# A change to a kernel

A Trainium2 kernel in Tile. Each change is traced through the code before it is run; then its result is given, and at the end why.

## The inputs

From the reference program:

~~~python
D_MODEL = 2048
BATCH = 1
SEQ = 512
DEPTH = 1
D_M = D_MODEL
N_M_HEADS = 8
M_V_DIM = D_M // N_M_HEADS
M_QK_DIM = M_V_DIM // 2
D_QK = N_M_HEADS * M_QK_DIM
D_G = D_MODEL
N_G_HEADS = 8
G_DIM = D_G // N_G_HEADS
D_MIX = D_M + D_G
CHUNK = 128
CONV_W = 4
EPS = 1e-6
COL_SIZES = (D_QK, D_QK, D_M, D_M, D_M, N_M_HEADS, N_M_HEADS, D_G, D_G, D_G)
D_IN = sum(COL_SIZES)
_first_inputs = first_inputs
_narrow_inputs = first_inputs
DEPTH_2 = 2
N_META = 16
D_MIX_2 = D_MODEL
CONV_W_2 = D_MIX_2 // 4
CONV_K = 31
HEAD_DIM = 64
N_HEADS = (D_MIX_2 // 2) // HEAD_DIM
N_KV = 4
GROUP = N_HEADS // N_KV
ATT_W = N_HEADS * HEAD_DIM
KV_W = N_KV * HEAD_DIM
WINDOW = 128
BLOCK = 128
ROT_DIM = HEAD_DIM // 4
ROPE_THETA = 500000.0
LRU_W = D_MIX_2 // 4
LRU_HEADS = 8
LRU_HEAD_DIM = LRU_W // LRU_HEADS
LRU_CONV_K = 4
LRU_C = 8.0
IN_WIDTHS = (CONV_W_2, CONV_W_2, CONV_W_2,
             ATT_W, KV_W, KV_W, ATT_W,
             LRU_W, LRU_W)
IN_TOTAL = sum(IN_WIDTHS)
LN_EPS = 1e-5
def setup_inputs(seed=0):
    out = dict(first_inputs(seed))
    for name, value in second_inputs(seed + 1).items():
        if name != "x":
            out[name + "_2"] = value
    return out
def setup_inputs(seed=0):
    import zlib
    import numpy as np
    out = dict(_drawn_inputs(seed))
    spreads = {}
    factors = {'ln_in_g_2': 2.855,
     'conv_dw_b_2': 8.0,
     'conv_ln_g_2': 52.567,
     'conv_ln_b_2': 53.044,
     'conv_pw_b_2': 38.531,
     'attn_sinks_2': 47.819,
     'lru_conv_b_2': 7.919,
     'lru_ba_2': 196.26,
     'lru_bx_2': 64.0,
     'ln_in_b_2': 3.76}
    for name, (base, spread) in spreads.items():
        noise = np.random.default_rng([zlib.crc32(name.encode()), seed]).standard_normal(out[name].shape)
        drawn = base * np.exp(spread * noise) if base else spread * noise
        out[name] = __import__('jax').numpy.asarray(drawn.astype(out[name].dtype))
    for name, factor in factors.items():
        out[name] = (out[name] * factor).astype(out[name].dtype)
    return out
~~~

## The kernel

This version passes the check below. Parts that the changes do not touch are left out, as marked.

~~~python
import numpy as np
from contextlib import ExitStack
import concourse.bass as bass
import concourse.tile as tile
from concourse import mybir
from concourse._compat import with_exitstack
from concourse.masks import make_identity
F32 = mybir.dt.float32
F32R = mybir.dt.float32r
I32 = mybir.dt.int32
BF16 = mybir.dt.bfloat16
AF = mybir.ActivationFunctionType
ALU = mybir.AluOpType
AX = mybir.AxisListType
PSUM = bass.MemoryType.PSUM
DRAM = bass.MemoryType.DRAM
P = 128
D = 2048
KT = D // P
S = 512
NCH = S // P
NH = 8
NEG = -1e30
META = 16
L2 = S + META
SLOT = L2 + 2
HALF = L2 // 2
PO = 512 - HALF
NSLOT = 64
ADD, SUB, MUL, MAXOP, MINOP = ALU.add, ALU.subtract, ALU.mult, ALU.max, ALU.min
class Ctx:
    pass
def copy_hi_lo(nc, hi, lo, src):
    a = nc.scalar.copy(hi, src)
    b = nc.vector.tensor_tensor(lo, src, hi.bitcast(F32), op=SUB)
    return a, b
def rsqrt_newton(nc, y, x, tmp, seed):
    nc.vector.tensor_scalar(seed, x.bitcast(I32), -0.5, 1597463007.0, MUL, ADD)
    cur = seed.bitcast(F32)
    for _ in range(3):
        nc.vector.scalar_tensor_tensor(tmp, cur, -0.5, cur, MUL, MUL)
        nc.vector.tensor_tensor(tmp, tmp, x, op=MUL)
        nc.vector.scalar_tensor_tensor(y, tmp, 1.5, cur, ADD, MUL)
        cur = y
def log1p_of_unit(nc, out, e, pool, shape, tag):
    d = pool.tile(shape, F32, tag=tag, name="l1d")
    t = pool.tile(shape, F32, tag=tag, name="l1t")
    nc.vector.tensor_scalar(d, e, 2.0, None, ADD)
    nc.vector.reciprocal(d, d)
    nc.vector.tensor_tensor(t, e, d, op=MUL)
    nc.vector.tensor_tensor(d, t, t, op=MUL)
    nc.vector.tensor_scalar(out, d, 2.0 / 15.0, 2.0 / 13.0, MUL, ADD)
    for n in (11, 9, 7, 5, 3, 1):
        nc.vector.tensor_tensor(out, out, d, op=MUL)
        nc.vector.tensor_scalar(out, out, 2.0 / n, None, ADD)
    nc.vector.tensor_tensor(out, out, t, op=MUL)
class Net:
    def __init__(self, ctx, tc, a):
        self.ctx, self.tc, self.nc, self.a = ctx, tc, tc.nc, a
        nc = self.nc
        self.share, self.turn = False, 0
        self.params, self.raw = {}, [None] * KT
        pool = lambda name, bufs, **k: ctx.enter_context(tc.tile_pool(name=name, bufs=bufs, **k))
        self.const = pool("const", 1)
        self.big = pool("big", NSLOT)
        self.wraw = pool("wraw", 3)
        self.whi = pool("whi", 2)
        self.wlo = pool("wlo", 2)
        self.tiny = pool("tiny", 2)
        self.pacc = pool("pacc", 2, space=PSUM)
        self.psm = pool("psm", 4, space=PSUM)
        self.dram = pool("dram", 1, space=DRAM)
        self.ident = self.const.tile([P, P], F32, name="ident")
        make_identity(nc, self.ident)
        self.ones = self.const.tile([P, P], F32, name="ones")
        nc.vector.memset(self.ones, 1.0)
    def slot(self, n=L2, dt=F32, name="slot"):
        return self.big.tile([P, n], dt, tag="big", name=name)
    def acc(self):
        return self.pacc.tile([P, 1024], F32, tag="acc", name="acc")
    def bank(self, name="sm"):
        return self.psm.tile([P, 512], F32, tag="sm", name=name)
    def after(self, ins, other):
        self.tc.add_manual_dep(ins.ins, other.ins.name, mybir.DependencyInfo(mybir.DependencyClass.NoSync, mybir.DependencyReason.DATA),
                               reason="slots in order")
    def weights(self, view):
        nc = self.nc
        views = view if isinstance(view, list) else [view]
        shape = [P] + [len(views)] * (len(views) > 1) + list(views[0].shape[1:])
        raw = self.wraw.tile(shape, F32, tag="raw", name="raw")
        for i, v in enumerate(views):
            nc.sync.dma_start(raw[:, i] if len(views) > 1 else raw, v)
        hi = self.whi.tile(shape, F32R, tag="hi", name="whi")
        lo = self.wlo.tile(shape, F32R, tag="lo", name="wlo")
        nc.scalar.copy(hi, raw)
        self.turn = (self.turn + 1) % 2
        eng = nc.gpsimd if self.share and self.turn else nc.vector
        eng.tensor_tensor(lo, raw, hi.bitcast(F32), op=SUB)
        return hi, lo
    def mm3(self, outs, wh, wl, xh, xl, first, last):
        mm = self.nc.tensor.matmul
        for o, s in outs:
            mm(o, wh, xh[:, s], start=first, stop=False)
        for o, s in outs:
            mm(o, wh, xl[:, s], start=False, stop=False)
        for o, s in outs:
            mm(o, wl, xh[:, s], start=False, stop=last)
    def stack(self, name, parts, pool=None, rows=None):
        nc = self.nc
        n = sum(int(np.prod(p.shape)) // P for p in parts)
        if rows is None:
            rows = self.const.tile([P, P], F32, tag="stackrows", name=name + "_rows")
        at = 0
        for p in parts:
            k = int(np.prod(p.shape)) // P
            src = p
            if len(p.shape) == 2:
                src = p.rearrange("a b -> (a b)")
            nc.gpsimd.dma_start(rows[at:at + k, :], src.rearrange("(k p) -> k p", p=P))
            at += k
        ps = self.bank()
        nc.tensor.transpose(ps[:, :n], rows[:n, :], self.ident[:n, :n])
        out = (pool or self.const).tile([P, n], F32, name=name)
        nc.vector.tensor_copy(out, ps[:, :n])
        return out
    def bcast_rows(self, cols, n, ps):
        for c in range(n):
            self.nc.tensor.matmul(ps[:, c * P:(c + 1) * P], cols[:, c:c + 1].to_broadcast([P, P]), self.ident,
                                  start=True, stop=True)
        return ps[:, :n * P]
    def block1(self):
        nc, a, tc = self.nc, self.a, self.tc
        with ExitStack() as ctx:
            pool = lambda name, bufs, **k: ctx.enter_context(tc.tile_pool(name=name, bufs=bufs, **k))
# ... lines 135 to 138 left out
            self.xT = self.dram.tile([KT, P, S], F32, name="xT")
# ... lines 140 to 147 left out
            self.cb = self.const.tile([P, KT], F32, name="cb")
            nc.vector.tensor_scalar(self.cb, cb, 0.5, None, MUL)
            self.mw4 = self.const.tile([P, KT], F32, name="mw4")
# ... lines 151 to 156 left out
    def load_x(self):
        nc, a = self.nc, self.a
        x = a["x"].rearrange("o t d -> (o t) d")
        ss = self.cst1.tile([P, NCH, 4], F32, name="ss")
# ... lines 161 to 168 left out
        for j in range(4):
            xt = [xts[j, c] for c in range(NCH)]
            for c, t in enumerate(xt):
                junk = self.w2k.tile([P, S], F32, tag="w2k", name="junk")
# ... lines 173 to 188 left out
        self.ss = ss
    def norm_x(self):
        nc = self.nc
        ms = self.cst1.tile([P, NCH], F32, name="ms")
        nc.vector.tensor_reduce(ms, self.ss, AX.X, ADD)
        nc.vector.tensor_scalar(ms, ms, 1.0 / D, 1e-6, MUL, ADD)
        r, tmp, seed = (self.cst1.tile([P, NCH], dt, name=n) for n, dt in (("r", F32), ("rt", F32), ("ri", I32)))
# ... lines 196 to 198 left out
        for k in range(KT):
            xs = self.w2k.tile([P, S], F32, tag="w2k", name="xs")
# ... lines 201 to 204 left out
    def proj1(self, col):
        w = self.a["w_in"][:, col:col + 256].rearrange("(k p) c -> p k c", p=P)
        ps = self.acc()
        for kc in range(KT // 4):
            wh, wl = self.ahead.pop(0) if self.ahead else self.weights(w[:, kc * 4:kc * 4 + 4, :])
            for k4 in range(4):
                k = kc * 4 + k4
                for j in range(2):
                    self.mm3([(ps[:, j * S:(j + 1) * S], slice(0, S))], wh[:, k4, j * P:(j + 1) * P],
                             wl[:, k4, j * P:(j + 1) * P], self.Xh[k], self.Xl[k], k == 0, k == KT - 1)
        return ps
    def proj1_tok(self, col):
        mm = self.nc.tensor.matmul
        w = self.a["w_in"][:, col:col + 256].rearrange("(k p) c -> p k c", p=P)
        ps = self.acc()
# ... lines 220 to 231 left out
    def gates1(self):
        nc, a, c1 = self.nc, self.a, self.cst1
        G = 40
        raw = self.wraw.tile([P, KT, G], F32, tag="raw", name="graw")
        nc.gpsimd.memset(raw, 0.0)
        w = a["w_in"].rearrange("(k p) c -> p k c", p=P)
        for at, col in ((0, 8192), (32, 8200)):
            nc.gpsimd.dma_start(raw[:, :, at:at + NH], w[:, :, col:col + NH])
        wh = self.whi.tile([P, KT, G], F32R, tag="hi", name="ghi")
        wl = self.wlo.tile([P, KT, G], F32R, tag="lo", name="glo")
        copy_hi_lo(nc, wh, wl, raw)
        ps = self.bank("gps")
        for k in range(KT):
            self.mm3([(ps[:G, :], slice(0, S))], wh[:, k, :], wl[:, k, :], self.Xh[k], self.Xl[k], k == 0, k == KT - 1)
        bi = c1.tile([NH, 1], F32, name="bi")
        bf = c1.tile([NH, 1], F32, name="bf")
        nc.gpsimd.dma_start(bi, a["b_igate"].rearrange("(h o) -> h o", o=1))
        nc.gpsimd.dma_start(bf, a["b_fgate"].rearrange("(h o) -> h o", o=1))
        tmp = lambda n: self.w2k.tile([NH, S], F32, tag="w2k", name=n)
# ... lines 251 to 256 left out
        nc.scalar.activation(e, e, AF.Exp, scale=-1.0)
# ... lines 258 to 260 left out
        one = self.ones[:NH, 0:1]
# ... lines 262 to 264 left out
        self.Mrow = c1.tile([NH, S], F32, name="Mrow")
        m = c1.tile([NH, NCH + 1], F32, name="m")
        nc.vector.memset(m, 0.0)
        sf = c1.tile([NH, NCH], F32, name="sf")
        for c in range(NCH):
            s = slice(c * P, (c + 1) * P)
            L = slice((c + 1) * P - 1, (c + 1) * P)
# ... lines 272 to 281 left out
        ps = self.bank("g4ps")
# ... lines 283 to 285 left out
        self.ga = c1.tile([P, NCH, NH], F32, name="ga")
        nc.vector.tensor_copy(self.ga, pv[:, :, 0:NH])
        self.gx = c1.tile([P, 3, NCH, NH], F32, name="gx")
        for i in range(3):
            nc.scalar.activation(self.gx[:, i], pv[:, :, 32 * (i + 1):32 * (i + 1) + NH], AF.Exp)
        dg = c1.tile([NH, NH, NCH], F32, name="dg")
        nc.vector.tensor_tensor(dg, sf[:, None, :].to_broadcast([NH, NH, NCH]),
                                self.ident[:NH, :NH, None].to_broadcast([NH, NH, NCH]), op=MUL)
        ps = self.bank("sfps")
        nc.tensor.matmul(ps[:, :NH * NCH], self.ones[:NH, :], dg.rearrange("p h c -> p (h c)"), start=True, stop=True)
        self.sfb = c1.tile([P, NH, NCH], F32, name="sfb")
        nc.vector.tensor_copy(self.sfb.rearrange("p h c -> p (h c)"), ps[:, :NH * NCH])
        self.negI = c1.tile([NH, NH], F32, name="negI")
        nc.vector.tensor_scalar(self.negI, self.ident[:NH, :NH], -1.0, None, MUL)
        self.cmask = c1.tile([P, P], F32, name="cmask")
# ... lines 301 to 303 left out
    def conv_silu(self, ps, ch, scale, rb=None):
        nc = self.nc
        if rb is not None:
            t = self.w2k.tile([P, S], F32, tag="w2k", name="psr")
# ... lines 308 to 310 left out
        acc = self.w2k.tile([P, S], F32, tag="w2k", name="cacc")
# ... lines 312 to 321 left out
    def mlstm_all(self):
        nc = self.nc
        for pair in range(NH // 2):
# ... lines 325 to 332 left out
            for j in range(2):
                h = pair * 2 + j
                vps = self.proj1_tok(2048 + h * 256)
                va = self.w4k.tile([P, NCH, 257], F32, tag="w4k", name="va")
# ... lines 337 to 345 left out
                for i in range(2):
                    z = zps[:, i * S:(i + 1) * S]
                    th = self.w2k.tile([P, S], F32, tag="w2k", name="thz")
# ... lines 349 to 353 left out
    def mlstm_head(self, h, q, k, va, y):
        nc = self.nc
        mm = nc.tensor.matmul
        w2k = lambda n: self.w2k.tile([P, S], F32, tag="w2k", name=n)
# ... lines 358 to 363 left out
        E = w2k("E")
# ... lines 365 to 372 left out
        kw = self.sm1.tile([P, NCH - 1, P], F32, tag="kw", name="kw", bufs=1)
        for c in range(NCH - 1):
            nc.scalar.activation(kw[:, c], kps[:, C4[c]], AF.Copy, scale=self.gx[:, 2, c, h:h + 1])
        num = self.w4k.tile([P, NCH, 257], F32, tag="w4k", name="num")
        C = None
        for c in range(NCH):
# ... lines 379 to 382 left out
            else:
                ips = self.bank("ips")
                mm(ips[:, :257], q[:, C4[c]], C, start=True, stop=True)
                t2 = self.sm1.tile([P, 257], F32, tag="t2", name="t2")
                nc.scalar.activation(t2, ips[:, :257], AF.Copy, scale=self.gx[:, 0, c, h:h + 1])
                nc.vector.tensor_tensor(num[:, c], nps[:, :257], t2, op=ADD)
            if c < NCH - 1:
                dps = self.bank("dps")
                mm(dps[:, :257], kw[:, c], va[:, c], start=True, stop=True)
                Cn = self.sm1.tile([P, 257], F32, tag="C", name="C")
# ... lines 393 to 396 left out
                C = Cn
        t4 = lambda n, dt=F32: self.tiny.tile([P, NCH], dt, tag=n, name=n)
# ... lines 399 to 403 left out
        for c in range(NCH):
            junk = self.sm1.tile([P, 256], BF16, tag="junk", name="junk", bufs=1)
# ... lines 406 to 417 left out
    def sgu_all(self):
        nc, a = self.nc, self.a
        mm = nc.tensor.matmul
        for h in range(NH):
            ws = self.sm1.tile([P, P], F32, tag="ws", name="ws", bufs=1)
# ... lines 423 to 427 left out
            wsT = self.sm1.tile([P, P], F32, tag="wsT", name="wsT", bufs=1)
            nc.vector.tensor_scalar(wsT, wps[:, :P], 0.5, None, MUL)
            mm(wps[:, P:2 * P], self.ones, wsT, start=True, stop=True)
            bs = self.sm1.tile([P, P], F32, tag="bs", name="bs", bufs=1)
            nc.gpsimd.dma_start(bs, a["b_spatial"][h:h + 1, :].to_broadcast([P, P]))
            nc.vector.tensor_scalar(bs, bs, 0.5, None, MUL)
            add = self.sm1.tile([P, 2, P], F32, tag="add", name="add", bufs=1)
# ... lines 435 to 438 left out
            vg = self.w4k.tile([P, NCH, 256], F32, tag="w4k", name="vg")
            nc.scalar.activation(vg, vps.rearrange("p (c v) -> p c v", c=NCH), AF.Gelu_apprx_tanh)
            bn = self.tiny.tile([P, NCH, 6], F32, tag="bn", name="bn")
            mv = self.tiny.tile([P, NCH, 2], F32, tag="mv", name="mv")
# ... lines 443 to 445 left out
            t4 = lambda n, dt=F32: self.tiny.tile([P, NCH], dt, tag=n, name=n)
# ... lines 447 to 457 left out
            for i in range(2):
# ... lines 459 to 461 left out
                sv = self.w2k.tile([P, S], F32, tag="w2k", name="sv")
# ... lines 463 to 467 left out
            for i in range(2):
                z = zps[:, i * S:(i + 1) * S]
                th = self.w2k.tile([P, S], F32, tag="w2k", name="thz")
# ... lines 471 to 474 left out
    def out1(self):
        nc, a = self.nc, self.a
        zs = []
        sums = [self.slot(S, name="sum%d" % i) for i in range(3)]
        cb = self.slot(S, name="cb")
        CG = 4
        def split(k):
            yh, yl = self.slot(S, F32R, "yh"), self.slot(S, F32R, "yl")
            copy_hi_lo(nc, yh, yl, self.y[k])
            return yh, yl
        ahead = []
        for at in range(0, KT, CG):
# ... lines 487 to 515 left out
            for j in range(CG):
# ... lines 517 to 529 left out
                sq, sq2 = (self.w2k.tile([P, S], F32, tag="w2k", name=n) for n in ("sq", "sq2"))
# ... lines 531 to 537 left out
        st = self.token_sums(sums, self.chunks(0, S))
        n = NCH
        t = lambda nm, dt=F32: self.tiny.tile([P, n], dt, tag=nm, name=nm)
# ... lines 541 to 551 left out
        for row, col, meta in ((self.A, A, 1.0), (self.B, B, 0.0)):
            nc.gpsimd.memset(row[:, :META], meta)
            self.token_bcast(row[:, META:], col, self.chunks(0, S))
    def raw_split(self, i, z, g, b, t0):
        nc = self.nc
        h, lo = self.slot(SLOT, F32R, "rh"), self.slot(SLOT, F32R, "rl")
        ts = slice(t0, L2)
        c = slice(i, i + 1)
        nc.scalar.activation(h[:, ts], z, AF.Copy, scale=g[:, c])
        nc.vector.scalar_tensor_tensor(lo[:, ts], z, g[:, c], h[:, ts].bitcast(F32), MUL, SUB)
        parts = [(slice(L2, L2 + 1), g[:, c]), (slice(L2 + 1, L2 + 2), b[:, c])]
        if t0:
            parts.append((slice(0, t0), self.meta[:, i]))
        for s, src in parts:
            nc.gpsimd.tensor_copy(h[:, s], src)
            nc.gpsimd.tensor_tensor(lo[:, s], src, h[:, s].bitcast(F32), op=SUB)
        self.raw[i] = (h, lo)
# ... lines 569 to 576 left out
        h, lo = self.slot(L2, F32R, "Hh"), self.slot(L2, F32R, "Hl")
# ... lines 578 to 581 left out
    def taken(self, ps):
        t = self.slot(SLOT, name="xr")
        self.nc.scalar.copy(t, ps)
        return t
    def from_raw(self, t):
        nc = self.nc
        x = t[:, :L2]
        nc.vector.tensor_tensor(x, x, self.A, op=MUL)
        nc.vector.scalar_tensor_tensor(x, self.B, t[:, L2:L2 + 1], x, MUL, ADD)
        nc.vector.tensor_scalar(x, x, t[:, L2 + 1:], None, ADD)
        return x
    def chunks(self, t0, t1):
        return [(s, min(s + P, t1)) for s in range(t0, t1, P)]
    def token_sums(self, sums, chunks):
        nc = self.nc
        n, m = len(chunks), len(sums)
        ps = self.bank("stps")
        st = self.tiny.tile([P, m, n], F32, tag="st%d" % (m * n), name="st")
        full = sum(e - s == P for s, e in chunks)
        if full < n:
            nc.vector.memset(st[:, :, full:], 0.0)
        for i, t in enumerate(sums):
            for c, (s, e) in enumerate(chunks):
                nc.tensor.matmul(ps[:e - s, i * n + c:i * n + c + 1], t[:, s:e], self.ones[:, 0:1], start=True, stop=True)
        pv = ps[:, :m * n].rearrange("p (m n) -> p m n", m=m)
        nc.vector.tensor_scalar(st[:, :, :full], pv[:, :, :full], 1.0 / D, None, MUL)
        if full < n:
            e = chunks[-1][1] - chunks[-1][0]
            nc.vector.tensor_scalar(st[:e, :, full:], pv[:e, :, full:], 1.0 / D, None, MUL)
        return st
    def variance(self, v, mean, meansq):
        nc = self.nc
        nc.vector.tensor_tensor(v, mean, mean, op=MUL)
        nc.vector.tensor_tensor(v, meansq, v, op=SUB)
        nc.vector.tensor_scalar(v, v, 0.0, None, MAXOP)
    def token_bcast(self, out, col, chunks):
        nc = self.nc
        for b in range(0, len(chunks), NCH):
            part = chunks[b:b + NCH]
            ps = self.bank("bcps")
            at = part[0][0]
            for c, (s, e) in enumerate(part):
                nc.tensor.matmul(ps[:, s - at:e - at], col[:e - s, b + c:b + c + 1].to_broadcast([e - s, P]),
                                 self.ident[:e - s, :e - s], start=True, stop=True)
            w = part[-1][1] - at
            nc.scalar.copy(out[:, at:at + w], ps[:, :w])
    def meta_norm(self):
        nc, a = self.nc, self.a
        t = self.w4k.tile([META, D // 2], F32, tag="w4k", name="mt0")
        t2 = self.w4k.tile([META, D // 2], F32, tag="w4k", name="mt1")
        bn = self.tiny.tile([META, 4, 6], F32, tag="bn", name="mbn")
        mv = self.tiny.tile([META, 2], F32, tag="mv", name="mmv")
# ... lines 634 to 638 left out
        q = lambda nm, dt=F32: self.tiny.tile([META, 1], dt, tag=nm, name=nm)
        var, r = q("ssq"), q("r4")
        nc.vector.tensor_scalar(var, mv[:, 1:2], 1e-5, None, ADD)
        rsqrt_newton(nc, r, var, q("t4"), q("s4", I32))
        ps = self.bank("mtps")
        for i, x in enumerate((t, t2)):
            nc.vector.tensor_scalar(x, x, mv[:, 0:1], r, SUB, MUL)
            for j in range(KT // 2):
                k = i * KT // 2 + j
                nc.tensor.transpose(ps[:, k * META:(k + 1) * META], x[:, j * P:(j + 1) * P], self.ident[:META, :META])
        self.meta = self.const.tile([P, KT, META], F32, name="meta")
        for k in range(KT):
            nc.vector.tensor_scalar(self.meta[:, k], ps[:, k * META:(k + 1) * META], self.lng[:, k:k + 1], None, MUL)
    def block2(self):
        nc, a, tc = self.nc, self.a, self.tc
        with ExitStack() as ctx:
            pool = lambda name, bufs, **k: ctx.enter_context(tc.tile_pool(name=name, bufs=bufs, **k))
            self.c2 = pool("c2", 1)
            self.w2 = pool("w2", 4)
            self.sp = pool("sp", 4)
            self.kab = pool("kab", 2)
            self.s2 = pool("s2", 2)
            c2 = self.c2
            self.cos = c2.tile([P, L2], F32, name="cos")
            self.sin = c2.tile([P, L2], F32, name="sin")
            nc.gpsimd.dma_start(self.cos, a["c_cos"])
            nc.gpsimd.dma_start(self.sin, a["c_sin"])
            self.band = c2.tile([P, 2 * P], F32, name="band")
            nc.gpsimd.memset(self.band, 0.0)
            nc.gpsimd.affine_select(out=self.band, in_=self.band, compare_op=ALU.is_gt, fill=NEG, base=0,
                                    pattern=[[1, 2 * P]], channel_multiplier=-1)
            nc.gpsimd.affine_select(out=self.band, in_=self.band, compare_op=ALU.is_ge, fill=NEG, base=P,
                                    pattern=[[-1, 2 * P]], channel_multiplier=1)
            self.mband = c2.tile([META, META], F32, name="mband")
# ... lines 673 to 675 left out
            self.own = c2.tile([P, NH], F32, name="own")
# ... lines 677 to 681 left out
            self.rep = c2.tile([META, NH, META], F32, name="rep")
# ... lines 683 to 685 left out
    def proj2(self, l, name, col, rows, xh, xl, t0=0, t1=L2, nc_=1):
        nk = rows // P
        w = self.a[name][l][:, col:col + nc_ * P].rearrange("(k p) c -> p k c", p=P)
        n, h = t1 - t0, (t1 - t0) // 4 * 2
        outs, views = [], []
        for _ in range(nc_):
            ps = self.acc()
            if n > 512:
                outs.append([(ps[:, 512 - h:512], slice(t0, t0 + h)), (ps[:, 512:512 + n - h], slice(t0 + h, t1))])
                views.append(ps[:, 512 - h:512 + n - h])
            else:
                outs.append([(ps[:, :n], slice(t0, t1))])
                views.append(ps[:, :n])
        kk = 8 // nc_
        for kc in range(0, nk, kk):
            wh, wl = self.weights(w[:, kc:kc + kk, :])
            for k8 in range(kk):
                k = kc + k8
                for j in range(nc_):
                    cs = slice(j * P, (j + 1) * P)
                    self.mm3(outs[j], wh[:, k8, cs], wl[:, k8, cs], xh[k], xl[k], k == 0, k == nk - 1)
        return views[0] if nc_ == 1 else views
    def inproj2(self, l, col, t0=0):
        return self.proj2(l, "w_in_2", col, D, self.Hh, self.Hl, t0)
    def W2(self, name="w2"):
        return self.w2.tile([P, L2], F32, tag="w2", name=name)
    def layer_params(self, l):
        nc, a = self.nc, self.a
        A = lambda n: a[n + "_2"][l]
# ... lines 715 to 719 left out
        at = 0
# ... lines 721 to 725 left out
        t = lambda n, w: self.const.tile([P, w], F32, name="%s%d" % (n, l))
# ... lines 727 to 730 left out
        q = lambda n: self.tiny.tile([P, 4], F32, tag=n, name=n)
        ab, e, lp = q("lab"), q("le"), q("llp")
        nc.scalar.activation(ab, p["lam"], AF.Abs)
        nc.scalar.activation(e, ab, AF.Exp, scale=-1.0)
        log1p_of_unit(nc, lp, e, self.tiny, [P, 4], "l1p")
        nc.vector.tensor_scalar(ab, p["lam"], -1.0, 0.0, MUL, MAXOP)
        nc.vector.tensor_tensor(lp, lp, ab, op=ADD)
# ... lines 738 to 748 left out
        self.share = True
# ... lines 750 to 794 left out
        self.share = False
        (self.out2_last if last else self.out2)(l)
    def gate(self, i, ps, t0):
        nc = self.nc
        th = self.W2("gth")[:, t0:L2]
        nc.scalar.activation(th, ps, AF.Tanh, scale=0.5)
        nc.vector.scalar_tensor_tensor(th, th, 1.0, ps, ADD, MUL)
        nc.gpsimd.tensor_tensor(self.y[i][:, t0:], self.y[i][:, t0:], th, op=MUL)
    def values(self, vs):
# ... lines 804 to 806 left out
        for i, vf in enumerate(vs):
            ps, pm = self.bank("vtps"), self.bank("vmps")
            for n in range(NCH):
                nc.tensor.transpose(ps[:, n * P:(n + 1) * P], vf[:, META + n * P:META + (n + 1) * P], self.ident)
            vt = self.slot(S, name="vt")
            nc.vector.tensor_copy(vt, ps)
            self.vt.append(vt)
            nc.tensor.transpose(pm[:META, :P], vf[:, :META], self.ident)
            nc.vector.tensor_copy(vm[:, i * P:(i + 1) * P], pm[:META, :P])
        self.vmeta = []
        for g in range(2):
            ps = self.bank("vrps")
            nc.tensor.matmul(ps[:, :P], self.rep.rearrange("k h q -> k (h q)"), vm[:, g * P:(g + 1) * P],
                             start=True, stop=True)
            t = self.slot(S, name="vmeta")
            nc.vector.tensor_tensor(
                t.rearrange("p (j r d) -> p j r d", j=2, r=4),
                ps[:, :P].rearrange("p (j d) -> p j d", j=2)[:, :, None, :].to_broadcast([P, 2, 4, 64]),
                self.own.rearrange("p (j r) -> p j r", j=2)[:, :, :, None].to_broadcast([P, 2, 4, 64]), op=MUL)
            self.vmeta.append(t)
    def rotary(self, ps, t0, name="q"):
        nc = self.nc
        t, sh = self.W2("rt")[:, t0:L2], self.W2("rs")[:, t0:L2]
        mask = [8 + i if i < 8 else i - 8 if i < 16 else i for i in range(32)]
        nc.vector.stream_shuffle(sh, ps, mask)
        nc.vector.tensor_tensor(t, ps, self.cos[:, t0:], op=MUL)
        nc.gpsimd.tensor_tensor(sh, sh, self.sin[:, t0:], op=MUL)
        q = self.slot(name=name)
        nc.gpsimd.tensor_tensor(q[:, t0:], t, sh, op=ADD)
        return q
    def keys(self, ps):
        nc = self.nc
        k = self.rotary(ps, 0, "k")
        self.ab = []
        for s in range(2):
            ab = self.kab.tile([P, 2, L2], F32, tag="kab", name="ab")
            src = k[64 * s:64 * s + 64, :]
            nc.gpsimd.memset(ab[64:, 0], 0.0)
            nc.gpsimd.memset(ab[:64, 1], 0.0)
            nc.scalar.copy(ab[:64, 0], src)
            nc.scalar.copy(ab[64:, 1], src)
            self.ab.append(ab)
    def attend(self, g, qs, last, others):
        nc = self.nc
        mm = nc.tensor.matmul
        ys = [self.slot(name="yatt") for _ in range(4)]
        for n in ([] if last else [-1]) + list(range(NCH)):
            nq = META if n < 0 else P
            c0 = 0 if n < 0 else META + n * P
            ps = self.attend_block(g, qs, n)
            for p in range(4):
                (nc.vector.tensor_copy if p % 2 else nc.scalar.copy)(ys[p][:, c0:c0 + nq], ps[:, p * P:p * P + nq])
            if n >= 0:
                next(others, None)
        self.y[4 + 4 * g:8 + 4 * g] = ys
    def attend_block(self, g, qs, n):
        nc = self.nc
        mm = nc.tensor.matmul
        meta = n < 0
        nq = META if meta else P
        qc = slice(0, META) if meta else slice(META + n * P, META + (n + 1) * P)
        nb = 0 if meta else P if n == 0 else 2 * P
        k0 = META + max(n - 1, 0) * P
        t8 = lambda nm: self.s2.tile([P, NH], F32, tag=nm, name=nm)[:nq]
        smp = self.bank("smp")
        for p in range(4):
            mm(smp[:nq, p * 32:(p + 1) * 32].rearrange("q (a k) -> q a k", a=2), qs[p][:, qc],
               self.ab[p // 2][:, :, 0:META], start=True, stop=True)
        sm3 = smp[:nq, :P].rearrange("q (h k) -> q h k", h=NH)
        pm = self.s2.tile([P, NH, META], F32, tag="pm", name="pm")[:nq]
        if meta:
            nc.vector.tensor_tensor(pm, sm3, self.mband[:, None, :].to_broadcast([META, NH, META]), op=ADD)
            sm3 = pm
        mx = t8("mx")
        nc.vector.tensor_reduce(mx, sm3, AX.X, MAXOP)
        nc.vector.tensor_tensor(mx, mx, self.pc["sink8"][:nq, g * NH:(g + 1) * NH], op=MAXOP)
        ss = []
        if not meta:
            mb = t8("mb")
            for p in range(4):
                ps = self.bank("sb")
                mm(ps[:, :2 * nb].rearrange("q (a k) -> q a k", a=2), qs[p][:, qc],
                   self.ab[p // 2][:, :, k0:k0 + nb], start=True, stop=True)
                s = self.sp.tile([P, L2], F32, tag="s", name="s")[:, :S]
                for i in range(2):
                    nc.vector.tensor_tensor_reduce(
                        out=s[:, i * nb:(i + 1) * nb], in0=ps[:, i * nb:(i + 1) * nb], in1=self.band[:, 2 * P - nb:],
                        scale=1.0, scalar=-3e38, op0=ADD, op1=MAXOP, accum_out=mb[:, 2 * p + i:2 * p + i + 1])
                ss.append(s)
            nc.vector.tensor_tensor(mx, mx, mb, op=MAXOP)
        nm, es, den = t8("nm"), t8("es"), t8("den8")
        nc.vector.tensor_scalar(nm, mx, -0.125, None, MUL)
        nc.vector.tensor_tensor(es, nm, self.pc["sink"][:nq, g * NH:(g + 1) * NH], op=ADD)
        nc.scalar.activation(es, es, AF.Exp)
        nc.vector.tensor_tensor(pm, sm3, mx[:, :, None].to_broadcast([nq, NH, META]), op=SUB)
        nc.scalar.activation(pm, pm, AF.Exp, scale=0.125)
        nc.vector.tensor_reduce(den, pm, AX.X, ADD)
        nc.vector.tensor_tensor(den, den, es, op=ADD)
        if not meta:
            sb = t8("sb8")
            for p in range(4):
                for i in range(2):
                    h = 2 * p + i
                    nc.scalar.activation(ss[p][:, i * nb:(i + 1) * nb], ss[p][:, i * nb:(i + 1) * nb], AF.Exp,
                                         scale=0.125, bias=nm[:, h:h + 1], accum_out=sb[:, h:h + 1])
            nc.vector.tensor_tensor(den, den, sb, op=ADD)
        nc.vector.reciprocal(den, den)
        nc.vector.tensor_scalar(den, den, 0.5, None, MUL)
        scale = lambda t, h0, h1: nc.gpsimd.tensor_tensor(
            t, t, den[:, h0:h1, None].to_broadcast([nq, h1 - h0, t.shape[2]]), op=MUL)
        scale(pm, 0, NH)
        tp = self.bank("ptm")
        nc.tensor.transpose(tp[:, :nq], pm.rearrange("q h k -> q (h k)"), self.ident[:nq, :nq])
        ptm = self.s2.tile([P, P], F32, tag="ptm", name="ptm")
        nc.vector.tensor_copy(ptm[:, :nq], tp[:, :nq])
        aps = self.bank("att")
        sk = dict(skip_group_check=True)
        for p in range(4):
            mm(aps[:, p * P:p * P + nq], self.vmeta[g][:, p * P:(p + 1) * P], ptm[:, :nq], start=p == 0, stop=meta, **sk)
        if meta:
            return aps
        for p in range(4):
            if p % 2:
                for i in range(2):
                    nc.scalar.activation(ss[p][:, i * nb:(i + 1) * nb], ss[p][:, i * nb:(i + 1) * nb], AF.Copy,
                                         scale=den[:, 2 * p + i:2 * p + i + 1])
            else:
                scale(ss[p][:, :2 * nb].rearrange("q (h k) -> q h k", h=2), 2 * p, 2 * p + 2)
        nh = nb // P
        for s in range(2):
            for i in range(2):
# ... lines 938 to 942 left out
                pt = self.sp.tile([P, S], F32, tag="pt", name="pt", bufs=2)
# ... lines 944 to 950 left out
    def lru_in(self, l, i, ps):
        nc, pc = self.nc, self.pc
        x = self.slot(name="lx")
        w = lambda j: pc["lcw"][:, 4 * j + i:4 * j + i + 1]
        nc.vector.tensor_scalar(x, ps, w(3), pc["lcb"][:, i:i + 1], MUL, ADD)
        for j in (2, 1, 0):
            s = 3 - j
            nc.vector.scalar_tensor_tensor(x[:, s:], ps[:, :L2 - s], w(j), x[:, s:], MUL, ADD)
        return x
    def lru_tile(self, l, i, x):
# ... lines 961 to 963 left out
        for n in ("lru_wa_2", "lru_wx_2"):
            bd = self.s2.tile([P, P], F32, tag="bd" + n, name="bd", bufs=1)
# ... lines 966 to 970 left out
        for ps, hs in out[0]:
            nc.scalar.activation(r[:, hs], ps, AF.Relu, scale=-1.0, bias=self.pc["ban"][:, i:i + 1])
            nc.scalar.activation(t[:, hs], ps, AF.Abs, bias=col("ba"))
        nc.scalar.activation(r, r, AF.Exp, scale=-1.0)
        nc.scalar.activation(t, t, AF.Tanh, scale=0.5)
        nc.vector.scalar_tensor_tensor(r, t, 1.0, r, ADD, MUL)
        for ps, hs in out[1]:
            nc.scalar.activation(t[:, hs], ps, AF.Tanh, scale=0.5, bias=col("bx"))
        nc.vector.scalar_tensor_tensor(x, t, 1.0, x, ADD, MUL)
        nc.scalar.activation(A, r, AF.Exp, scale=self.pc["cln"][:, i:i + 1])
        nc.scalar.activation(r, r, AF.Tanh, scale=self.pc["clp"][:, i:i + 1])
# ... lines 982 to 985 left out
    def lru_end(self, tiles):
        nc = self.nc
        for A, w, x in tiles:
            s = nc.scalar.activation(w, w, AF.Sqrt)
            self.after(s, self.last)
        for i, (A, w, x) in enumerate(tiles):
            nc.vector.scalar_tensor_tensor(x, x, 0.25, w, MUL, MUL)
            nc.vector.tensor_tensor_scan(w, A, x, 0.0, MUL, ADD)
            self.y[12 + i] = w
    def conv31(self, i, gps, vps):
        nc = self.nc
        th = self.slot(name="cth")
        nc.scalar.activation(th, gps, AF.Tanh, scale=0.5)
        nc.vector.scalar_tensor_tensor(th, th, 1.0, vps, ADD, MUL)
        c = self.slot(name="conv")
        nc.vector.tensor_scalar(c, th, self.pc["dw"][:, 30, i:i + 1], self.pc["dwb"][:, i:i + 1], MUL, ADD)
        for j in range(29, -1, -1):
            s = 30 - j
            nc.vector.scalar_tensor_tensor(c[:, s:], th[:, :L2 - s], self.pc["dw"][:, j, i:i + 1], c[:, s:], MUL, ADD)
        return c
    def halves(self, w, t):
        out = []
        for hs in (slice(0, HALF), slice(HALF, L2)):
            ps = self.bank("half")[:, :HALF]
            self.nc.tensor.matmul(ps, w, t[:, hs], start=True, stop=True)
            out.append((ps, hs))
        return out
    def conv_norm(self, cs, parts):
# ... lines 1014 to 1029 left out
        for ps, hs in self.halves(self.ones, q):
# ... lines 1031 to 1034 left out
        hs, ls = [], []
        for i, c in enumerate(cs):
# ... lines 1037 to 1042 left out
            copy_hi_lo(nc, h, lo, c)
            hs.append(h)
            ls.append(lo)
        parts += [hs, ls]
    def pointwise(self, l, hs, ls, last):
        nc, a, pc = self.nc, self.a, self.pc
        t0 = META if last else 0
        for ct in range(2):
            wh, wl = self.weights(a["conv_pw_w_2"][l][:, ct * 256:(ct + 1) * 256].rearrange("(k p) c -> p k c", p=P))
            for j in range(2):
                i = 2 * ct + j
                ps = self.acc()
                if last:
                    outs, view = [(ps[:, 0:S], slice(META, L2))], ps[:, 0:S]
                else:
                    outs = [(ps[:, PO:512], slice(0, HALF)), (ps[:, 512:512 + HALF], slice(HALF, L2))]
                    view = ps[:, PO:PO + L2]
                for k in range(4):
                    self.mm3(outs, wh[:, k, j * P:(j + 1) * P], wl[:, k, j * P:(j + 1) * P], hs[k], ls[k], k == 0, k == 3)
                self.y[i] = self.slot(name="yc")
                nc.scalar.activation(self.y[i][:, t0:], view, AF.Identity, scale=0.5, bias=pc["pwb"][:, i:i + 1])
    def split_y(self, ts):
        nc = self.nc
        yh, yl, prev = [], [], None
        for k in range(KT):
            h = self.slot(L2, F32R, "y2h")
            lo = self.slot(L2, F32R, "y2l") if k < KT - 1 else self.sp.tile([P, L2], F32R, tag="s", name="y2l")
            first, then = copy_hi_lo(nc, h[:, ts], lo[:, ts], self.y[k][:, ts])
            if prev is not None:
                self.after(first, prev)
            prev = then
            yh.append(h)
            yl.append(lo)
        self.y = None
        return yh, yl
    def out2(self, l):
        nc, pc = self.nc, self.pc
        alpha = 4.0 ** 0.25
        yh, yl = self.split_y(slice(0, L2))
        sums = self.kab.tile([P, 2, L2], F32, tag="kab", name="sums")
        cab = self.kab.tile([P, 2, L2], F32, tag="kab", name="cab")
        for i in range(KT):
            ps = self.proj2(l, "w_out_2", i * P, D, yh, yl)
            t = self.W2("zt")
            nc.vector.scalar_tensor_tensor(t, self.Hh[i].bitcast(F32), alpha, ps, MUL, ADD)
            z = self.W2("z2")
            nc.vector.scalar_tensor_tensor(z, self.Hl[i].bitcast(F32), alpha, t, MUL, ADD)
            if i == 0:
                for ps, hs in self.halves(self.ones, z):
                    nc.vector.tensor_scalar(cab[:, 0, hs], ps, 1.0 / P, None, MUL)
            nc.vector.tensor_tensor(z, z, cab[:, 0], op=SUB)
            if i == 0:
                nc.gpsimd.tensor_copy(sums[:, 0], z)
                nc.scalar.activation(sums[:, 1], z, AF.Square)
            else:
                add = nc.gpsimd if i < KT - 1 else nc.vector
                add.tensor_tensor(sums[:, 0], sums[:, 0], z, op=ADD)
                nc.scalar.activation(t, z, AF.Square)
                add.tensor_tensor(sums[:, 1], sums[:, 1], t, op=ADD)
            self.raw_split(i, z, pc["pg"], pc["pb"], 0)
        ch = self.chunks(0, L2)
        st = self.token_sums([sums[:, 0], sums[:, 1]], ch)
        q = lambda nm, dt=F32: self.tiny.tile([P, len(ch)], dt, tag=nm + "5", name=nm)
        v, A, B = q("ov"), q("oA"), q("oB")
        self.variance(v, st[:, 0], st[:, 1])
        nc.vector.tensor_scalar(v, v, 1e-5, None, ADD)
        rsqrt_newton(nc, A, v, q("t4"), q("s4", I32))
        nc.vector.scalar_tensor_tensor(B, st[:, 0], -1.0, A, MUL, MUL)
        self.A, self.B = self.slot(name="A"), self.slot(name="B")
        self.token_bcast(self.A, A, ch)
        self.token_bcast(self.B, B, ch)
    def out2_last(self, l):
        nc, a = self.nc, self.a
        mm = nc.tensor.matmul
        alpha = 4.0 ** 0.25
        yh, yl = self.split_y(slice(META, L2))
        z = [[None] * 4 for _ in range(NCH)]
        for j in range(4):
            hs = []
            for q in range(4):
                h = self.W2("ht")[:, :S]
                i = 4 * j + q
                (nc.gpsimd if q % 2 else nc.vector).tensor_tensor(
                    h, self.Hh[i][:, META:].bitcast(F32), self.Hl[i][:, META:].bitcast(F32), op=ADD)
                hs.append(h)
            for c in range(NCH):
                ps = self.bank("htps")
                for q in range(4):
                    nc.tensor.transpose(ps[:, q * P:(q + 1) * P], hs[q][:, c * P:(c + 1) * P], self.ident)
                z[c][j] = self.slot(S, name="zt")
                if c % 2:
# ... lines 1134 to 1137 left out
        for j in range(4):
            for t, n in ((g, "ln_post_g_2"), (b, "ln_post_b_2")):
                row = self.slot(S, name="row")
                nc.gpsimd.dma_start(row, a[n][l:l + 1, j * S:(j + 1) * S].to_broadcast([P, S]))
                t.append(row)
        bn = self.s2.tile([P, NCH, 4, 6], F32, tag="fbn", name="fbn", bufs=1)
        for j, cs in ((0, (0, 1, 2, 3)), (1, (0, 1, 2, 3)), (2, (0, 1, 2, 3)), (3, (0, 1)), (3, (2, 3))):
# ... lines 1145 to 1164 left out
    def out_tokens(self, cs, z, bn, g, b):
        nc, out = self.nc, self.a["out"]
        n = len(cs)
        t = lambda nm, dt=F32: self.tiny.tile([P, n], dt, tag=nm + "f", name=nm)
        mv = self.tiny.tile([P, n, 2], F32, tag="mvf", name="mvf")
# ... lines 1170 to 1187 left out
def tile_net(ctx, tc, args, stage=99):
    net = Net(ctx, tc, args)
    net.block1()
    net.block2()
def _tables():
    half = 8
    inv = (np.float32(500000.0) ** (-np.arange(half, dtype=np.float32) / np.float32(half))).astype(np.float32)
    ang = np.arange(L2, dtype=np.float32)[:, None] * inv[None, :]
    c, s = np.cos(ang).T, np.sin(ang).T
    cos, sin = np.ones((64, L2), np.float32), np.zeros((64, L2), np.float32)
    cos[:half], cos[half:2 * half] = c, c
    sin[:half], sin[half:2 * half] = -s, s
    return {"c_cos": np.concatenate([cos, cos]), "c_sin": np.concatenate([sin, sin])}
_INS = ["x", "norm_w", "w_in", "conv_w", "conv_b", "b_igate", "b_fgate", "mlstm_norm_w", "sgu_norm_w", "sgu_norm_b",
# ... lines 1202 to 1205 left out
def kernel(**inputs):
# ... lines 1207 to 1212 left out
    for n, v in values.items():
        arrays[f"in_{n}_dram"] = v
        args[n] = nc.dram_tensor(f"in_{n}_dram", v.shape, mybir.dt.from_np(v.dtype), kind="ExternalInput").ap()
    args["out"] = nc.dram_tensor("out_0_dram", (1, S, D), F32, kind="ExternalOutput").ap()
# ... lines 1217 to 1221 left out
~~~

## The check

Each version is built for the chip and then run in the instruction-level simulator with its race detector on. The run must end, and the outputs must be finite and agree with the reference within bounds. A version can fail by a data race, a semaphore race, a deadlock, NaN or inf, wrong values, a read of memory that it has not written, or a refusal by the build. The simulator fills memory that was never written with NaN and refuses most reads of bytes that still belong to an earlier tile. Tile gives a tile its slot at its first write; tiles of one tag take their slots in the order in which the code first writes them, while other ready work may be reordered; a deadlock over slots is found when the kernel is built.

## Change 1, to the kernel above

~~~diff
--- before.py
+++ after.py
@@ -58,7 +58,7 @@
     def __init__(self, ctx, tc, a):
         self.ctx, self.tc, self.nc, self.a = ctx, tc, tc.nc, a
         nc = self.nc
-        self.share, self.turn = False, 0
+        self.share, self.turn, self.third, self.wmore = False, 0, 0, None
         self.params, self.raw = {}, [None] * KT
         pool = lambda name, bufs, **k: ctx.enter_context(tc.tile_pool(name=name, bufs=bufs, **k))
         self.const = pool("const", 1)
@@ -90,8 +90,13 @@
         raw = self.wraw.tile(shape, F32, tag="raw", name="raw")
         for i, v in enumerate(views):
             nc.sync.dma_start(raw[:, i] if len(views) > 1 else raw, v)
-        hi = self.whi.tile(shape, F32R, tag="hi", name="whi")
-        lo = self.wlo.tile(shape, F32R, tag="lo", name="wlo")
+        whi, wlo = self.whi, self.wlo
+        if self.wmore is not None:
+            self.third = (self.third + 1) % 3
+            if self.third == 0:
+                whi = wlo = self.wmore
+        hi = whi.tile(shape, F32R, tag="hi", name="whi")
+        lo = wlo.tile(shape, F32R, tag="lo", name="wlo")
         nc.scalar.copy(hi, raw)
         self.turn = (self.turn + 1) % 2
         eng = nc.gpsimd if self.share and self.turn else nc.vector
@@ -655,8 +660,8 @@
             pool = lambda name, bufs, **k: ctx.enter_context(tc.tile_pool(name=name, bufs=bufs, **k))
             self.c2 = pool("c2", 1)
             self.w2 = pool("w2", 4)
+            self.wmore = pool("wmore", 1)
             self.sp = pool("sp", 4)
-            self.kab = pool("kab", 2)
             self.s2 = pool("s2", 2)
             c2 = self.c2
             self.cos = c2.tile([P, L2], F32, name="cos")
@@ -836,16 +841,16 @@
         return q
     def keys(self, ps):
         nc = self.nc
-        k = self.rotary(ps, 0, "k")
-        self.ab = []
+        k, x = self.rotary(ps, 0, "k"), self.slot(name="kx")
+        for i in range(2):
+            nc.scalar.copy(x[64 - 64 * i:128 - 64 * i, :], k[64 * i:64 * i + 64, :])
+        self.k = k, x
+        self.kmeta = self.s2.tile([P, 2, 2, META], F32, tag="kmeta", name="kmeta", bufs=1)
+        nc.gpsimd.memset(self.kmeta, 0.0)
         for s in range(2):
-            ab = self.kab.tile([P, 2, L2], F32, tag="kab", name="ab")
-            src = k[64 * s:64 * s + 64, :]
-            nc.gpsimd.memset(ab[64:, 0], 0.0)
-            nc.gpsimd.memset(ab[:64, 1], 0.0)
-            nc.scalar.copy(ab[:64, 0], src)
-            nc.scalar.copy(ab[64:, 1], src)
-            self.ab.append(ab)
+            for i in range(2):
+                h = slice(64 * i, 64 * i + 64)
+                nc.gpsimd.tensor_copy(self.kmeta[h, s, i], self.k[s ^ i][h, :META])
     def attend(self, g, qs, last, others):
         nc = self.nc
         mm = nc.tensor.matmul
@@ -871,7 +876,7 @@
         smp = self.bank("smp")
         for p in range(4):
             mm(smp[:nq, p * 32:(p + 1) * 32].rearrange("q (a k) -> q a k", a=2), qs[p][:, qc],
-               self.ab[p // 2][:, :, 0:META], start=True, stop=True)
+               self.kmeta[:, p // 2], start=True, stop=True)
         sm3 = smp[:nq, :P].rearrange("q (h k) -> q h k", h=NH)
         pm = self.s2.tile([P, NH, META], F32, tag="pm", name="pm")[:nq]
         if meta:
@@ -883,16 +888,21 @@
         ss = []
         if not meta:
             mb = t8("mb")
-            for p in range(4):
-                ps = self.bank("sb")
-                mm(ps[:, :2 * nb].rearrange("q (a k) -> q a k", a=2), qs[p][:, qc],
-                   self.ab[p // 2][:, :, k0:k0 + nb], start=True, stop=True)
-                s = self.sp.tile([P, L2], F32, tag="s", name="s")[:, :S]
-                for i in range(2):
-                    nc.vector.tensor_tensor_reduce(
-                        out=s[:, i * nb:(i + 1) * nb], in0=ps[:, i * nb:(i + 1) * nb], in1=self.band[:, 2 * P - nb:],
-                        scale=1.0, scalar=-3e38, op0=ADD, op1=MAXOP, accum_out=mb[:, 2 * p + i:2 * p + i + 1])
-                ss.append(s)
+            for s in range(2):
+                pss = [self.bank("sb") for _ in range(2)]
+                for p in (2 * s, 2 * s + 1):
+                    for i in range(2):
+                        h = slice(64 * i, 64 * i + 64)
+                        mm(pss[i][:, p % 2 * nb:(p % 2 + 1) * nb], qs[p][h, qc], self.k[s ^ i][h, k0:k0 + nb],
+                           start=True, stop=True)
+                for p in (2 * s, 2 * s + 1):
+                    t = self.sp.tile([P, L2], F32, tag="s", name="s")[:, :S]
+                    for i in range(2):
+                        nc.vector.tensor_tensor_reduce(
+                            out=t[:, i * nb:(i + 1) * nb], in0=pss[i][:, p % 2 * nb:(p % 2 + 1) * nb],
+                            in1=self.band[:, 2 * P - nb:], scale=1.0, scalar=-3e38, op0=ADD, op1=MAXOP,
+                            accum_out=mb[:, 2 * p + i:2 * p + i + 1])
+                    ss.append(t)
             nc.vector.tensor_tensor(mx, mx, mb, op=MAXOP)
         nm, es, den = t8("nm"), t8("es"), t8("den8")
         nc.vector.tensor_scalar(nm, mx, -0.125, None, MUL)
@@ -1079,8 +1089,7 @@
         nc, pc = self.nc, self.pc
         alpha = 4.0 ** 0.25
         yh, yl = self.split_y(slice(0, L2))
-        sums = self.kab.tile([P, 2, L2], F32, tag="kab", name="sums")
-        cab = self.kab.tile([P, 2, L2], F32, tag="kab", name="cab")
+        s1, s2, cab = (self.sp.tile([P, L2], F32, tag="s", name=n) for n in ("sum1", "sum2", "cab"))
         for i in range(KT):
             ps = self.proj2(l, "w_out_2", i * P, D, yh, yl)
             t = self.W2("zt")
@@ -1089,19 +1098,19 @@
             nc.vector.scalar_tensor_tensor(z, self.Hl[i].bitcast(F32), alpha, t, MUL, ADD)
             if i == 0:
                 for ps, hs in self.halves(self.ones, z):
-                    nc.vector.tensor_scalar(cab[:, 0, hs], ps, 1.0 / P, None, MUL)
-            nc.vector.tensor_tensor(z, z, cab[:, 0], op=SUB)
+                    nc.vector.tensor_scalar(cab[:, hs], ps, 1.0 / P, None, MUL)
+            nc.vector.tensor_tensor(z, z, cab, op=SUB)
             if i == 0:
-                nc.gpsimd.tensor_copy(sums[:, 0], z)
-                nc.scalar.activation(sums[:, 1], z, AF.Square)
+                nc.gpsimd.tensor_copy(s1, z)
+                nc.scalar.activation(s2, z, AF.Square)
             else:
                 add = nc.gpsimd if i < KT - 1 else nc.vector
-                add.tensor_tensor(sums[:, 0], sums[:, 0], z, op=ADD)
+                add.tensor_tensor(s1, s1, z, op=ADD)
                 nc.scalar.activation(t, z, AF.Square)
-                add.tensor_tensor(sums[:, 1], sums[:, 1], t, op=ADD)
+                add.tensor_tensor(s2, s2, t, op=ADD)
             self.raw_split(i, z, pc["pg"], pc["pb"], 0)
         ch = self.chunks(0, L2)
-        st = self.token_sums([sums[:, 0], sums[:, 1]], ch)
+        st = self.token_sums([s1, s2], ch)
         q = lambda nm, dt=F32: self.tiny.tile([P, len(ch)], dt, tag=nm + "5", name=nm)
         v, A, B = q("ov"), q("oA"), q("oB")
         self.variance(v, st[:, 0], st[:, 1])
~~~

### Trace

1. The hunks, in order.
- `__init__`: adds `self.third = 0` and `self.wmore = None`.
- `weights`: once `wmore` exists, every third call takes `hi` and `lo` from it, tags "hi" and "lo".
- `block2`: adds pool `wmore` (bufs 1) and drops pool `kab` (bufs 2).
- `keys`: new "big" slot `kx`, the half-swapped `k`; `self.k = k, x`; new `kmeta` [128,2,2,16] in `s2`, bufs 1.
- `attend_block`, meta scores: moving operand `kmeta[:, p // 2]`.
- `attend_block`, band scores: K=64 matmuls into two "sm" banks `pss[0]`, `pss[1]`.
- `out2`: `s1`, `s2`, `cab` become tiles of `sp`, tag "s" (bufs 4).

2. `weights`. In block1 `wmore` is None, so nothing changes. In block2 `third` runs 1, 2, 0, and the third call uses `wmore`. The two tags differ, so `hi` and `lo` hold one slot each. The next use comes three calls later and waits for the matmuls that read the earlier pair. Of the weights, those matmuls need only ones written earlier, so these slots by themselves form no cycle. The writers are still `nc.scalar.copy(hi, raw)` and the `tensor_tensor` into `lo`.

3. SBUF growth per partition. A weight tile such as [128,8,128] or [128,4,256] fp32 takes 4096 B. `wmore` adds 8192 B and `kmeta` adds 2·2·16·4 = 256 B, 8448 B together. `kab` held 2 slots of 2·528·4 = 4224 B, which is 8448 B. The two figures match. The whole total cannot be formed, since the block1 pools and some block2 tiles are left out.

4. Values in `keys`. For i=0, `x[64:128] = k[0:64]`; for i=1, `x[0:64] = k[64:128]`. All 128 partitions and 528 columns of `x` are written. ScalarE reads at one quadrant start and writes at another, all of them 0 or 64, SBUF to SBUF.
The old `ab[s][:, i]` held key head s on half i and zeros on the other half. The new source is `self.k[s ^ i][h]`:
- s=0, i=0: `k[0:64]`, head 0.
- s=0, i=1: `x[64:128]`, head 0.
- s=1, i=0: `x[0:64]`, head 1.
- s=1, i=1: `k[64:128]`, head 1.
Each entry is head s on half i, as required.

5. `kmeta`. `nc.gpsimd.memset(self.kmeta, 0.0)` writes every byte, then four copies fill `[h, s, i]` with [64,16] blocks. Input and output share partitions `h`, both in SBUF, which is legal for GpSimd. The memset and the copies write the same tile, so Tile tracks the order. `kmeta[:, p // 2]` is [128,2,16] and matches the output `q a k` with a=2, k=16. With bufs 1, the second `keys` call waits for the first group's meta matmuls. The old `kab` held both `ab` tiles in its two slots, so it already forced a wait at the same place, for the band matmuls too.

6. Band matmuls. For n=0: nb=128, k0=16, key columns 16:144, outputs at 0:128 and 128:256. For n=1: nb=256, k0=16, columns 16:272, outputs 0:256 and 256:512. For n=3: k0=272, columns 272:528, which ends at L2=528. Each output lies inside one 512-column bank. Stationary `qs[p][h, qc]` is [64,128] and moving `self.k[s ^ i][h, ...]` is [64,nb]; both start at partition 64·i.
Do two row tiles write one bank? The Trainium skill, "PSUM — Partial Sum Buffer", warns that different row tiles writing one bank and quadrant collide. Row tile i=0 writes only `pss[0]`, and i=1 writes only `pss[1]`. `pss = [self.bank("sb") for _ in range(2)]` makes these two live tiles, hence two banks.
Does the second `start=True` harm the first result in the bank? The same page says that this flag clears written-bits and leaves data. Every matmul here has `start=True, stop=True` and nothing accumulates, so columns 0:nb keep their values.

7. Evacuation. `t[:, i*nb:(i+1)*nb]` reads `pss[i][:, p % 2 * nb:...]`, which is head 2p+i; `accum_out` goes to `mb[:, 2p+i]`. `ss` is appended in the order p = 0, 1, 2, 3. One PSUM input and one SBUF input per instruction is legal. The loop variable `s` is now an int; the later `for s in range(2)` rebinds it, and no printed line uses the old meaning.

8. "sm" slots, four banks. `smp` stays live until `tensor_tensor(pm, sm3, mx...)`, which needs all of `mb`. s=0 takes two banks, three live in all. For s=1, `pss[0]` takes the fourth and `pss[1]` waits for an s=0 bank. Those banks free after four reduces, which need two "s" slots and `mb`, and nothing from s=1. If the previous block's `aps` still holds a bank, its copies into `ys` depend on nothing in this block. The chain has no cycle.

9. "s" slots in `out2`. `split_y` puts the last `y2l` (k=15) in tag "s", read by every `proj2` up to i=15. `s1`, `s2`, `cab` make four live tiles against bufs 4, so the tag is exactly full. The earlier "s" tiles are the score tiles, whose last printed uses are in `attend_block`.
Does the write order clash with the creation order? Creation runs `s1`, `s2`, `cab`; at i=0 the writes run `cab`, then `s1`, then `s2`. Slots are given at first write, in code write order: `y2l`, `cab`, `s1`, `s2`. Four slots serve four tiles without a wait.
First reads: `cab[:, hs]` covers 0:264 and 264:528 before the subtraction; `tensor_copy(s1, z)` and `activation(s2, z, AF.Square)` write all columns before the adds at i=1. `s1` and `s2` are released after `token_sums`, `cab` after its last subtraction, all before the next layer's scores. In `out2_last` only `y2l` uses the tag in the printed lines.

10. "big" slots, 64. Before the change `k` was released after the copies in `keys`. Now `k` and `kx` live through `attend`, two more tiles. In `attend`, the countable tiles are `Hh`/`Hl` 32, `ys` 4, `qs` 4, `vt` and `vmeta` 2 each, `k` and `x` 2, which makes 46. The second group adds 4 finished `y` tiles, 50. The conv tiles driven by `next(others, None)` and the LRU tiles come on top. Their schedule sits in `layer`, which is left out, so the peak is not formed here. In `out2` the count is untouched, because `k` and `x` have no reader after `attend`.

11. Removed blocks. The `ab` memsets and copies carried only the wait covered in step 5. No printed line still names `self.kab` or `self.ab`.

12. Weighing. No printed line yields a fault. The open points are the "big" peak in step 10 (up to 14 slots spare by the visible count) and the pool space in step 3, where growth equals the space freed. The riskiest new access is the pair of row-tiled matmuls in flight together, closed by `pss = [self.bank("sb") for _ in range(2)]` with output `pss[i]`. The forecast is that this version passes.

Verdict before the run: it passes the check (chance of passing: 77 in 100).

### Result

The version passed the check.

## Why change 1 passed

A near version failed with a data race:

~~~text
PsumBankConflict: PSUM bank conflict (core 0): PE WRITE(sb_15288) and the earlier PE WRITE(sb_15288) both use PSUM bank 4, partitions 0-31, and nothing orders them: the earlier instruction is PE instruction #10090 and engine PE is only synchronized with PE instructions through #10076. PSUM collision: two Tensor Engine matmuls from different row tiles (stationary operands at SBUF partitions 0 and 64, tiling mode 64x128) write the same PSUM bank quadrant (partitions 0-127 and 0-127) without ordering. The PE array runs different row tiles of one tiling mode concurrently; on trn2 this is NRT error 1004 (PSUM_COLLISION) at 4 or more fp32 columns per matmul and silently wrong sums at 1-2 columns.
[cut]
~~~

From that version to this one:

~~~diff
--- before.py
+++ after.py
@@ -889,15 +889,19 @@
         if not meta:
             mb = t8("mb")
-            for p in range(4):
-                ps = self.bank("sb")
-                for i in range(2):
-                    h = slice(64 * i, 64 * i + 64)
-                    mm(ps[:, i * nb:(i + 1) * nb], qs[p][h, qc], self.k[p // 2 ^ i][h, k0:k0 + nb], start=True, stop=True)
-                s = self.sp.tile([P, L2], F32, tag="s", name="s")[:, :S]
-                for i in range(2):
-                    nc.vector.tensor_tensor_reduce(
-                        out=s[:, i * nb:(i + 1) * nb], in0=ps[:, i * nb:(i + 1) * nb], in1=self.band[:, 2 * P - nb:],
-                        scale=1.0, scalar=-3e38, op0=ADD, op1=MAXOP, accum_out=mb[:, 2 * p + i:2 * p + i + 1])
-                ss.append(s)
+            for s in range(2):
+                pss = [self.bank("sb") for _ in range(2)]
+                for p in (2 * s, 2 * s + 1):
+                    for i in range(2):
+                        h = slice(64 * i, 64 * i + 64)
+                        mm(pss[i][:, p % 2 * nb:(p % 2 + 1) * nb], qs[p][h, qc], self.k[s ^ i][h, k0:k0 + nb],
+                           start=True, stop=True)
+                for p in (2 * s, 2 * s + 1):
+                    t = self.sp.tile([P, L2], F32, tag="s", name="s")[:, :S]
+                    for i in range(2):
+                        nc.vector.tensor_tensor_reduce(
+                            out=t[:, i * nb:(i + 1) * nb], in0=pss[i][:, p % 2 * nb:(p % 2 + 1) * nb],
+                            in1=self.band[:, 2 * P - nb:], scale=1.0, scalar=-3e38, op0=ADD, op1=MAXOP,
+                            accum_out=mb[:, 2 * p + i:2 * p + i + 1])
+                    ss.append(t)
             nc.vector.tensor_tensor(mx, mx, mb, op=MAXOP)
         nm, es, den = t8("nm"), t8("es"), t8("den8")
~~~

The riskiest place is the band-score block of `attend_block`. The change replaces one K=128 matmul over a zero-padded `ab` with K=64 matmuls whose operands start at partition 0 (i=0) or 64 (i=1). These are two different row tiles.

The rule is that two row tiles of one tiling mode must not write one PSUM bank quadrant without ordering. It comes from the Trainium skill, "PSUM — Partial Sum Buffer", and the message states the same rule and the same error 1004.

The near version took one `ps = self.bank("sb")` per p and wrote `ps[:, i * nb:(i + 1) * nb]` for both i. Its message names `sb_15288` twice, bank 4, with stationary operands at partitions 0 and 64. Disjoint columns of the bank did not help.

This version takes `pss = [self.bank("sb") for _ in range(2)]` and writes `pss[i][:, p % 2 * nb:(p % 2 + 1) * nb]`. Each tile receives one row tile only, and two live tiles occupy two banks. The two writes that share a bank come from the same row tile. Both carry `start=True, stop=True`, so cleared written-bits cost no data.

The original kernel put both heads in one bank safely, because a single full-height matmul wrote them. A run on the chip: not run.

The trace in hindsight. Step 6 decided it: it asked whether two row tiles write one bank and closed the question with the two-tile `pss` line, the exact place where the near version failed.

Step 10 rested on left-out lines: the "big" count of 46 and 50 omits the tiles scheduled in `layer`, and the two `vt` tiles assume a length of `vs` that is not printed. Step 3 could not form the total space; its 8448 B added against 8448 B freed recounts correctly. Step 9 relied on the score tiles ending inside the partly unprinted `attend_block`. The pass settles all three doubts for the build and the simulator: the pools fit and no slot cycle forms.

To carry over. When a change splits a 128-partition matmul into matmuls whose operands start at different partitions (0 and 64), check that each row tile writes its own live PSUM tile, or that a wait or an explicit drain orders their writes, since without ordering even disjoint columns of one bank quadrant collide.
